# A change to a kernel

A Trainium2 kernel in Tile. Each change is traced through the code before it is run; then its result is given, and at the end why.

## The inputs

From the reference program:

~~~python
D_MODEL = 1024
BATCH = 1
SEQ = 512
DEPTH = 1
CHUNK = 64
Q_BLOCK = 128
FOX_HEADS = 8
FOX_HEAD_DIM = 64
FOX_WIDTH = FOX_HEADS * FOX_HEAD_DIM
MLSTM_HEADS = 4
MLSTM_INNER = D_MODEL
MLSTM_V_DIM = MLSTM_INNER // MLSTM_HEADS
MLSTM_QK_DIM = MLSTM_V_DIM // 2
CONV_WIDTH = 4
D_FF = -(-(8 * D_MODEL) // (3 * 256)) * 256
FOX_FORGET_BIAS = 3.0
MLSTM_FORGET_BIAS = 3.0
LN_EPS = 1e-5
IN_SPLITS = (FOX_WIDTH, FOX_WIDTH, FOX_WIDTH, FOX_HEADS,
             MLSTM_INNER, MLSTM_INNER, MLSTM_HEADS, MLSTM_HEADS, MLSTM_INNER,
             D_MODEL, D_MODEL)
D_IN = sum(IN_SPLITS)
kernel_name = "hybrid_fox_mlstm_adaln_deepnorm_block"
_first_inputs = setup_inputs
_narrow_inputs = setup_inputs
~~~

The reference program's inputs, by name, type and shape:

~~~text
x: float32 [1, 512, 1024]
c: float32 [1, 1024]
w_ada: float32 [1, 1024, 6144]
b_ada: float32 [1, 6144]
w_in: float32 [1, 1024, 6672]
b_in: float32 [1, 6672]
conv_w: float32 [1, 4, 1024]
conv_b: float32 [1, 1024]
w_mq: float32 [1, 4, 256, 128]
w_mk: float32 [1, 4, 256, 128]
mh_norm_g: float32 [1, 1024]
w_pa: float32 [1, 512, 1024]
w_pb: float32 [1, 1024, 1024]
w_out: float32 [1, 1024, 1024]
ln1_g: float32 [1, 1024]
ln1_b: float32 [1, 1024]
w_ffn_in: float32 [1, 1024, 5632]
w_ffn_down: float32 [1, 2816, 1024]
ln2_g: float32 [1, 1024]
ln2_b: float32 [1, 1024]
~~~

## The kernel

This version passes the check below. Parts that the changes do not touch are left out, as marked.

~~~python
import math
from contextlib import ExitStack
import concourse.bass as bass
import concourse.tile as tile
from concourse import bass_utils, mybir
from concourse._compat import with_exitstack
F32 = mybir.dt.float32
F32R = mybir.dt.float32r
BF16 = mybir.dt.bfloat16
AF = mybir.ActivationFunctionType
ALU = mybir.AluOpType
PSUM = bass.MemoryType.PSUM
DRAM = bass.MemoryType.DRAM
P = 128
D = 1024
S = 512
KT = 8
TB = 4
DFF = 2816
FT = DFF // P
NH = 8
MH = 4
QK_OFF = {"fq": 0, "fk": 512, "mu": 1544, "mo": 3600, "ga": 4624, "gb": 5648}
FM_BIAS = {"fq": 0, "fk": 4, "mu": 8, "mo": 16, "ga": 24, "gb": 32}
GV = 528
GVH = 264
EPS = 1e-5
# ... lines 28 to 34 stand in the diff
    out = [("start", k) for k in range(KT)]
    out += [("gv", j) for j in range(4)]
    def mu(h):
        return [("mu", 2 * h), ("mu", 2 * h + 1)]
    def mvqk(h):
        return [("mv", 2 * h), ("mv", 2 * h + 1), ("mqk", h)]
    out += mvqk(0)
    out += [("fq", 2), ("fk", 2)]
    out += mu(1) + mvqk(1)
# ... lines 44 to 57 left out
    out += [("wo", k) for k in range(KT)]
    for f in range(FT):
        out += [("fg", f), ("fu", f)]
    for q in range(4):
        out += [("dn", q * 6 + j) for j in range(6)]
    return out
def chunk_width(key):
    n, i = key
    if n == "start":
        return len(START) * P
    if n == "gv":
        return 2 * GV
    if n == "mqk":
        return 512
    if n == "pa":
        return 512
    if n == "dn" and i % 6 == 5:
# ... lines 75 to 81 stand in the diff
    V, A, G, T = nc.vector, nc.scalar, nc.gpsimd, nc.tensor
    const = ctx.enter_context(tc.tile_pool(name="const", bufs=1))
    dram = ctx.enter_context(tc.tile_pool(name="dram", bufs=1, space=DRAM))
# ... lines 85 to 103 stand in the diff
    conv_b = colt[:, 120:128]
# ... lines 105 to 111 stand in the diff
    o = 0
    for key in PLAN:
        offs[key] = o
# ... lines 115 to 124 stand in the diff
        st["dma"] = nc.sync.dma_start(raw[:, :w], wpk[offs[key]:offs[key] + P * w].rearrange("(p w) -> p w", p=P))
# ... lines 126 to 136 stand in the diff
            emit_chunk(st["n"])
            st["n"] += 1
    def get(key, ahead=AHEAD):
        prefetch(key, ahead)
        return st["tiles"].pop(key)
    def mm3(ps, lhs, rhs, first, last, pin=False):
        lh, ll = lhs
        rh, rl = rhs
        m = T.matmul(ps, lh, rh, start=first, stop=False)
        if pin:
            tc.keep_in_program_order(m)
        T.matmul(ps, lh, rl, start=False, stop=False)
        T.matmul(ps, ll, rh, start=False, stop=last)
    def split(hi, lo, src):
# ... lines 151 to 156 stand in the diff
            V.bn_stats(stt[:, h, :], src[:, h * 512:(h + 1) * 512])
        return stt
    def ln_finish(stt):
        mv = small.tile([P, 2], F32, tag="lnmv", name="lnmv")
        V.bn_aggr(mv, stt)
        rs = small.tile([P, 1], F32, tag="lnrs", name="lnrs")
        V.tensor_scalar(rs, mv[:, 1:2], EPS, None, ALU.add)
        G.tensor_tensor(rs, rs, mhalf, ALU.pow)
        return mv[:, 0:1], rs
    def nmr(mu_, rs):
        t = small.tile([P, 1], F32, tag="nmr", name="nmr")
        V.tensor_scalar(t, mu_, rs, -1.0, ALU.mult, ALU.mult)
        return t
    def after(ins, prev):
        tc.add_manual_dep(ins.ins, prev.ins.name, mybir.DependencyInfo(mybir.DependencyClass.NoSync, mybir.DependencyReason.DATA), reason="issue order")
        return ins
    def scope(**kw):
        e = ExitStack()
        return e, e.enter_context(tc.tile_pool(**kw))
    h_s, hp = scope(name="hp", bufs=1)
    hhi = hp.tile([P, KT, S], F32R, name="hhi")
    hlo = hp.tile([P, KT, S], F32R, name="hlo")
# ... lines 179 to 184 stand in the diff
    def s_tile(name):
        return ps.tile([P, S], F32, tag="s", name=name)
    def tr_tile(name):
        return ps.tile([P, S], F32, tag="tr", name=name)
    def o_tile(name):
        return ps.tile([P, S], F32, tag="o", name=name)
    rot = {"i": 0}
# ... lines 192 to 198 stand in the diff
        e = bg["e"]
        bg["e"] += 1
        pool = xs if e < 16 and e % 4 >= 2 else adap
        wt = pool.tile([P, VW], F32, tag="adaw", name=f"adaw{e}", bufs=2)[:, 0:D]
        tc.keep_in_program_order(nc.sync.dma_start(wt, wada[e]))
        return e, wt
    def ada_reduce(e, wt, pin=False):
        t = small.tile([P, 1], F32, tag="adas", name=f"adas{e}")
        r_ = V.tensor_tensor_reduce(wt, wt, cb, 1.0, 0.0, ALU.mult, ALU.add, t)
# ... lines 208 to 213 stand in the diff
    ks = {}
    qs = {}
    mup = {}
    def evac_fm(name, b, ps):
        bc = FM_BIAS[name] + b
        bias = b_in[:, bc:bc + 1]
        halves = (slice(0, 64), slice(64, 128))
        if name == "fq":
            for hh in range(2):
                own, oth = halves[hh], halves[1 - hh]
                th = fox.tile([P, S], F32R, tag=f"qh{hh}", name=f"qh{hh}_{b}")
                tl = fox.tile([P, S], F32R, tag=f"ql{hh}", name=f"ql{hh}_{b}")
                A.activation(th[own, :], ps[own, :], AF.Identity, bias=bias[own])
                V.scalar_tensor_tensor(tl[own, :], ps[own, :], bias[own], th[own, :].bitcast(F32), ALU.add, ALU.subtract)
                nc.gpsimd.dma_start(th[oth, :], th[own, :])
                nc.gpsimd.dma_start(tl[oth, :], tl[own, :])
                qs[2 * b + hh] = (th, tl)
        elif name == "fk":
            for hh in range(2):
                own, oth = halves[hh], halves[1 - hh]
                t = fox.tile([P, S], F32R, tag=f"k{hh}", name=f"k{hh}_{b}")
                A.activation(t[own, :], ps[own, :], AF.Identity, bias=bias[own])
                V.scalar_tensor_tensor(t[oth, :], ps[own, :], bias[own], t[own, :].bitcast(F32), ALU.add, ALU.subtract)
                ks[2 * b + hh] = t
        elif name == "mu":
            t = mla.tile([P, S + 3], F32, tag="mup", name=f"mup{b}", bufs=3)
            G.memset(t[:, 0:3], 0.0)
            A.activation(t[:, 3:], ps, AF.Identity, bias=b_in[:, bc:bc + 1])
            mup[b] = t
        elif name == "mo":
# ... lines 244 to 247 left out
            A.activation(t, ps, AF.Tanh, bias=halfc[:, bc:bc + 1], scale=0.5)
            V.tensor_scalar(t, t, 1.0, halfc[:, 40 + b:41 + b], ALU.add, ALU.mult)
            return t
    xs_s, xs = scope(name="xs", bufs=4)
    crow = xs.tile([1, D], F32, name="crow", bufs=1)
    nc.sync.dma_start(crow, c.rearrange("(a d) -> a d", a=1))
    xts = []
    for tb in range(TB):
        xt = xs.tile([P, D], F32, tag="xt", name=f"xt{tb}")
        tc.keep_in_program_order(nc.sync.dma_start(xt, x[tb * P:(tb + 1) * P, :]))
        xts.append(xt)
    aw = [ada_load(), ada_load()]
    tc.keep_in_program_order(nc.sync.dma_start(colt, cols))
    for hf in range(2):
        s_ = slice(hf * S, hf * S + S)
# ... lines 263 to 301 stand in the diff
    V.tensor_scalar(halfc[:, 0:40], b_in, 0.5, None, ALU.mult)
    V.tensor_scalar(halfc[:, 40:48], mh_g, 0.5, None, ALU.mult)
# ... lines 304 to 309 stand in the diff
        return hhi[:, k, sl], hlo[:, k, sl]
    def gemm_fm(name, b):
        hi, lo = get((name, b))
        if name in ("ga", "gb") and b > 1:
            for _ in range(3):
                ada_block()
        ps = acc_tile(f"{name}{b}")
        for k in range(KT):
            s_ = slice(k * P, (k + 1) * P)
            mm3(ps, (hi[:, s_], lo[:, s_]), hk(k), k == 0, k == KT - 1)
            if k in (3, KT - 1):
# ... lines 321 to 324 left out
    def fill(n):
        while n > 0 and queue:
            try:
                next(queue[0])
                n -= 1
            except StopIteration:
                queue.pop(0)
    def drain():
        fill(10 ** 6)
    gvt = [fox.tile([P, GVH], F32, tag="pT", name=f"gvt{i}") for i in range(2)]
    for i in range(2):
        after(nc.sync.dma_start(gvt[i], gvb[i * GVH:(i + 1) * GVH].partition_broadcast(P)), st["dma"])
    mvt = {0: fox.tile([P, S], F32, tag="mvt", name="mvt0", bufs=1)}
    after(nc.sync.dma_start(mvt[0], mvb[0:S].partition_broadcast(P)), st["dma"])
    gpre = fox.tile([P, TB, 16], F32, name="gpre", bufs=1)
    v = fox.tile([P, TB, 512], F32, tag="v", name="v", bufs=1)
    gvw = [get(("gv", j), ahead=0) for j in range(4)]
    gv_bank = (acc_tile, acc_tile, s_tile, s_tile, acc_tile, acc_tile, o_tile, o_tile)
    def gv_half(hf, *tbs_):
        pg = {tb: gv_bank[hf * TB + tb](f"gv{hf}{tb}") for tb in tbs_}
        for j in range(4):
            hi, lo = gvw[j]
# ... lines 347 to 350 left out
        for tb in tbs_:
# ... lines 352 to 356 left out
    for tb in range(TB):
# ... lines 358 to 363 left out
    A.activation(g1_, g1_, AF.Exp, scale=-1.0)
    gate_act = A.activation(g1_, g1_, AF.Ln, bias=1.0)
    V.scalar_tensor_tensor(lf, gpre[:, :, 0:12], 0.0, g1_, ALU.min, ALU.subtract)
    for tb in range(2, TB):
# ... lines 368 to 381 left out
    for tb in range(TB):
# ... lines 383 to 391 left out
    for tb in range(TB):
# ... lines 393 to 395 left out
    A.activation(em, em, AF.Exp, scale=-1.0)
    nM = fox.tile([4, S], F32, tag="pT", name="nM")
# ... lines 398 to 400 left out
    def conv(b):
# ... lines 402 to 407 left out
        A.activation(th, xc, AF.Tanh, scale=0.5)
# ... lines 409 to 411 left out
        hi = mla.tile([P, S], F32R, tag="uhi", name=f"uhi{b}")
        lo = mla.tile([P, S], F32R, tag="ulo", name=f"ulo{b}")
# ... lines 414 to 424 left out
        A.activation(t, gemm_done.pop((name, f)), AF.Tanh, bias=halfc[:, bc:bc + 1], scale=0.5)
# ... lines 426 to 437 left out
    def prep(h):
# ... lines 439 to 443 left out
        for tb in range(TB):
            ps = acc_tile(f"mv{h}_{tb}")
            for k in range(KT):
                hi, lo = (w0, w1)[k // 4]
                s_ = slice((k % 4) * 256, (k % 4) * 256 + 256)
                mm3(ps[:, :256], hk(k, slice(tb * P, (tb + 1) * P)), (hi[:, s_], lo[:, s_]), k == 0, k == KT - 1)
            vt = mla.tile([P, 256], F32, tag="th", name=f"vt{h}_{tb}", bufs=1)
            V.tensor_tensor(vt, ps[:, :256], mvt[h // 2][:, (h % 2) * 256:(h % 2) * 256 + 256], ALU.add)
            split(vh[:, tb, 0:256], vl[:, tb, 0:256], vt)
            yield
        vx[h] = (vh, vl)
        hi, lo = get(("mqk", h))
        for i, dst in ((0, mq), (1, mk)):
            ps = acc_tile(f"mqk{h}_{i}")
            for k in range(2):
                s_ = slice((i * 2 + k) * P, (i * 2 + k + 1) * P)
                uh, ul = us[2 * h + k]
                mm3(ps, (hi[:, s_], lo[:, s_]), (uh, ul), k == 0, k == 1)
            t = mla.tile([P, S], F32, tag=f"qk{i}", name=f"qk{i}_{h}")
            A.copy(t, ps)
            dst[h] = t
        yield
    def fox_scores(h):
        fb = fox.tile([P, S], F32, tag="fb", name=f"fb{h}")
        nc.scalar.dma_start(fb, rowd[4 + h:5 + h, :].rearrange("a s -> (a s)").partition_broadcast(P))
        qh, ql = qs[h]
        kt = ks[h]
        Ps = []
        for qb in range(TB):
            n = (qb + 1) * P
            m = max(n, 256)
            ps = s_tile(f"fs{h}_{qb}")
            T.matmul(ps[:, :m], qh[:, qb * P:n], kt[:, :m], start=True, stop=False)
            T.matmul(ps[:, :m], ql[:, qb * P:n], kt[:, :m], start=False, stop=False)
            T.matmul(ps[:, qb * P:n], identb, maskb, start=False, stop=True)
            L = fox.tile([P, n], F32, tag=f"L{qb}", name=f"L{h}_{qb}")
            mx = small.tile([P, 1], F32, tag="mx", name=f"mx{h}_{qb}")
            V.tensor_tensor_reduce(L, ps[:, :n], fb[:, :n], -0.125, 3.0e38, ALU.add, ALU.min, mx)
            sm = small.tile([P, 1], F32, tag="sm", name=f"sm{h}_{qb}")
            A.activation(L, L, AF.Exp, bias=mx, scale=-1.0, accum_out=sm)
            V.reciprocal(sm, sm)
# ... lines 485 to 524 stand in the diff
    hm = hmp.tile([P, KT, S], F32, name="hm")
    mlb_s, mlb = scope(name="mlb", bufs=2, side="right")
    mvt[1] = mlb.tile([P, S], F32, tag="mvt", name="mvt1", bufs=1)
    nc.sync.dma_start(mvt[1], mvb[S:D].partition_broadcast(P))
    SSC = 0.25 * 128 ** -0.5
    def ml_scores(h):
        nb = mlb.tile([P, S], F32, tag="nb", name=f"nb{h}")
        nc.scalar.dma_start(nb, rowd[h:h + 1, :].rearrange("a s -> (a s)").partition_broadcast(P))
        Ws = []
        for j in range(TB):
            n = S - j * P
            E = mlb.tile([P, n], F32, tag="E", name=f"E{h}_{j}")
            A.activation(E, nb[:, j * P:], AF.Exp, bias=gc[:, j, h:h + 1])
            G.affine_select(out=E[:, 0:P], in_=E[:, 0:P], pattern=[[1, P]], compare_op=ALU.is_ge, fill=0.0, base=0, channel_multiplier=-1)
            ps = s_tile(f"ms{h}_{j}")
            T.matmul(ps[:, :n], mk[h][:, j * P:(j + 1) * P], mq[h][:, j * P:], start=True, stop=True)
            V.scalar_tensor_tensor(E, ps[:, :n], SSC, E, ALU.mult, ALU.mult)
            Eh = mlb.tile([P, n], F32R, tag=f"Eh{j}", name=f"Eh{h}_{j}")
            El = mlb.tile([P, n], F32R, tag=f"El{j}", name=f"El{h}_{j}")
            split(Eh, El, E)
            Ws.append((Eh, El))
        return Ws
    def ml_num(h, tb, Ws):
        po = o_tile(f"mn{h}_{tb}")
        for j in range(tb + 1):
            s_ = slice((tb - j) * P, (tb - j + 1) * P)
            mm3(po[:, 0:258], [w[:, s_] for w in Ws[j]], [t[:, j, :] for t in vx[h]], j == 0, j == tb)
        stt = small.tile([P, 6], F32, tag="mst", name=f"mst{h}_{tb}")
        V.bn_stats(stt, po[:, 0:256])
        mv = small.tile([P, 2], F32, tag="mmv", name=f"mmv{h}_{tb}")
        V.bn_aggr(mv, stt)
        r = small.tile([P, 2], F32, tag="mr", name=f"mr{h}_{tb}")
        V.tensor_scalar(r[:, 0:1], po[:, 256:257], -1.0, em[:, tb, h:h + 1], ALU.mult, ALU.max)
        V.tensor_tensor(r[:, 0:1], po[:, 256:257], r[:, 0:1], ALU.max)
# ... lines 559 to 569 left out
    for h in range(MH):
        while h not in mk:
# ... lines 572 to 576 left out
        for tb in range(TB):
            fill(1)
            nxt = ml_num(h, tb + 1, Ws) if tb + 1 < TB else None
# ... lines 580 to 586 left out
        for i in range(2):
            b = 2 * h + i
            V.tensor_tensor(hm[:, b, :], tr[i], mot.pop(b), ALU.mult)
    drain()
    mlb_s.close()
    hml_s, hml = scope(name="hml", bufs=1, side="right")
    hmhi = [hml.tile([P, S], F32R, name=f"hmhi{b}") for b in range(KT)]
    hmlo = [hml.tile([P, S], F32R, name=f"hmlo{b}") for b in range(KT)]
    for b in range(KT):
        split(hmhi[b], hmlo[b], hm[:, b, :])
    def pb_block(f):
        pb = s_tile(f"pb{f}")
        hi, lo = get(("pb", f))
        for k in range(KT):
            s_ = slice(k * P, (k + 1) * P)
            mm3(pb, (hi[:, s_], lo[:, s_]), (hmhi[k], hmlo[k]), k == 0, k == KT - 1)
        tb_ = tbs.pop(f)
        V.scalar_tensor_tensor(tb_, tb_, 1.0, pb, ALU.add, ALU.mult)
        yt = tb_ if f > 0 else hml.tile([P, S], F32, tag="gb", name="y0", bufs=2)
        V.tensor_tensor(yt, tb_, tas.pop(f), ALU.add)
        return yt
    for f in range(KT):
        if f > 0:
            queue.extend([gate_unit("ga", f), gate_unit("gb", f)])
            drain()
        pa = s_tile(f"pa{f}")
        hi, lo = get(("pa", f))
        for k in range(4):
            s_ = slice(k * P, (k + 1) * P)
            mm3(pa, (hi[:, s_], lo[:, s_]), (atthi[:, k, :], attlo[:, k, :]), k == 0, k == 3)
        V.scalar_tensor_tensor(tas[f], tas[f], 1.0, pa, ALU.add, ALU.mult)
        if f > 0:
            yt = pb_block(f - 1)
# ... lines 620 to 625 stand in the diff
    split(yhi[:, KT - 1, :], ylo[:, KT - 1, :], pb_block(KT - 1))
    while bg["e"] < 48:
        ada_block()
    V.tensor_scalar(sc2p, mods[:, 24:32], 1.0, None, ALU.add)
    V.tensor_scalar(mods[:, 16:24], mods[:, 16:24], 0.5, None, ALU.mult)
    grow = dram.tile([2, 8, P], F32, name="grow")
    for i, c0 in ((0, 16), (1, 40)):
        pg = tr_tile(f"pg{i}")
        T.transpose(pg[0:8, 0:P], mods[:, c0:c0 + 8], ident)
        gt = small.tile([8, P], F32, tag="gt", name=f"gt{i}", bufs=1)
        V.tensor_copy(gt, pg[0:8, 0:P])
        nc.sync.dma_start(grow[i], gt)
    hml_s.close()
    hm_s.close()
    mix_s.close()
    x1_s, x1p = scope(name="x1p", bufs=1, side="right")
    xz = [x1p.tile([P, D], F32, name=f"xz{tb}") for tb in range(TB)]
# ... lines 643 to 648 stand in the diff
    ws = [get(("wo", k), ahead=0) for k in range(4)]
    nc.sync.dma_start(g1b, grow[0].rearrange("a b -> (a b)").partition_broadcast(P))
    nc.sync.dma_start(xz[0], x[0:P, :])
    ws += [get(("wo", k), ahead=0) for k in range(4, KT)]
    after(nc.sync.dma_start(l1g, lnp[0].partition_broadcast(P)), st["dma"])
    after(nc.sync.dma_start(l1b, lnp[1].partition_broadcast(P)), st["dma"])
    for tb in range(1, TB):
        after(nc.sync.dma_start(xz[tb], x[tb * P:(tb + 1) * P, :]), st["dma"])
    zst = [small.tile([P, 2, 6], F32, tag="zst", name=f"zst{tb}") for tb in range(TB)]
    def resid1(tb, half, ps):
        s_ = slice(half * S, half * S + S)
        t = lnq.tile([P, S], F32, tag="zt", name=f"zt{half}{tb}", bufs=2)
        V.tensor_tensor(t, ps, g1b[:, s_], ALU.mult)
        V.scalar_tensor_tensor(xz[tb][:, s_], xz[tb][:, s_], ALPHA, t, ALU.mult, ALU.add)
        V.bn_stats(zst[tb][:, half, :], xz[tb][:, s_])
    def wo_mm(ps, half, k, tb, first, last, pin):
        hi, lo = ws[k]
        s_ = slice(half * S, half * S + S)
        ts_ = slice(tb * P, (tb + 1) * P)
        mm3(ps, (yhi[:, k, ts_], ylo[:, k, ts_]), (hi[:, s_], lo[:, s_]), first, last, pin)
    wops, seen = {}, {}
    def wo_seg(half, tb, ks_):
        if (half, tb) not in wops:
            wops[(half, tb)] = acc2(f"wo{half}{tb}")
        for k in ks_:
            n = seen.get((half, tb), 0)
            wo_mm(wops[(half, tb)], half, k, tb, n == 0, n == KT - 1, k == ks_[0])
            seen[(half, tb)] = n + 1
    xhs = {}
    def ln1_a(tb):
        mu_, rs = ln_finish(zst[tb])
        V.scalar_tensor_tensor(xz[tb], xz[tb], mu_, l1g, ALU.subtract, ALU.mult)
        V.scalar_tensor_tensor(xz[tb], xz[tb], rs, l1b, ALU.mult, ALU.add)
        mu_, rs = ln_finish(ln_stats(xz[tb]))
        xh = lnq.tile([P, D], F32, tag="xh", name=f"xh{tb}")
        A.activation(xh, xz[tb], AF.Identity, bias=nmr(mu_, rs), scale=rs)
        xhs[tb] = xh
# ... lines 686 to 692 stand in the diff
                T.transpose(pt[:, i * P:(i + 1) * P], xh[:, (g * 4 + i) * P:(g * 4 + i + 1) * P], ident)
            for i in range(4):
                d = g * 4 + i
                s_ = slice(i * P, (i + 1) * P)
                sh, sc = mods[:, 32 + d:33 + d], sc2p[:, d:d + 1]
                A.activation(h32[:, d, :] if tb < TB - 1 else hhi[:, d, ts_], pt[:, s_], AF.Identity, bias=sh, scale=sc)
                if tb == TB - 1:
# ... lines 700 to 708 stand in the diff
    wo_seg(0, 1, lo4)
    wo_seg(0, 0, hi4)
    resid1(0, 0, wops[(0, 0)])
    wo_seg(1, 0, hi4)
    resid1(0, 1, wops[(1, 0)])
    ln1_a(0)
    wo_seg(0, 1, hi4)
    resid1(1, 0, wops[(0, 1)])
    wo_seg(1, 1, all8)
    resid1(1, 1, wops[(1, 1)])
    ln1_a(1)
    wo_seg(0, 2, all8)
    resid1(2, 0, wops[(0, 2)])
    ln1_b(0)
    wo_seg(1, 2, all8)
    resid1(2, 1, wops[(1, 2)])
    ln1_a(2)
    wo_seg(0, 3, lo4)
# ... lines 727 to 791 stand in the diff
        s_ = slice((k % 4) * 256, (k % 4) * 256 + 256)
        ts_ = slice(tb * P, (tb + 1) * P)
# ... lines 794 to 800 stand in the diff
    for q in range(4):
        pss = [acc2(f"dn{q}{tb}") for tb in range(TB)]
        kl = FT if q < 3 else 8
# ... lines 804 to 809 stand in the diff
            ws = [get(("dn", q * 6 + j), ahead=0) for j in range(2, 6)]
        for tb in range(TB):
            for k in range(kl, FT):
                dn_mm(pss[tb], k, tb, ws[k // 4 - 2])
            resid2(tb, q, pss[tb])
            if q < 3:
                continue
            mu_, rs = ln_finish(dst_[tb])
            for hf in range(2):
                s_ = slice(hf * S, hf * S + S)
                V.scalar_tensor_tensor(xz[tb][:, s_], xz[tb][:, s_], mu_, l2g[:, s_], ALU.subtract, ALU.mult)
                V.scalar_tensor_tensor(xz[tb][:, s_], xz[tb][:, s_], rs, l2b[:, s_], ALU.mult, ALU.add)
                nc.sync.dma_start(out[tb * P:(tb + 1) * P, s_], xz[tb][:, s_])
    f_s.close()
    a_s.close()
    x1_s.close()
def _layout(inp):
# ... lines 827 to 836 left out
    def chunk(key):
        n, i = key
        if n == "start":
            return np.concatenate([w_in[i * P:(i + 1) * P, QK_OFF[m] + b * P:QK_OFF[m] + (b + 1) * P] for m, b in START], axis=1)
        if n == "gv":
            return rows(wgv, 2 * i, 2 * i + 2, 0, GV)
        if n in QK_OFF:
            return fm(w_in, QK_OFF[n] + i * P)
        if n == "mv":
            c0 = 2568 + (i // 2) * 256
            return rows(w_in, (i % 2) * 4, (i % 2) * 4 + 4, c0, c0 + 256)
        if n == "mqk":
            return np.concatenate([fm(f["w_mq"][i], 0), fm(f["w_mk"][i], 0)], axis=1)
        if n == "pa":
            return fm(f["w_pa"], i * P)
        if n == "pb":
            return fm(f["w_pb"], i * P)
        if n == "wo":
            return rows(f["w_out"], i, i + 1, 0, D)
        if n == "fg":
            return fm(f["w_ffn_in"], i * P)
        if n == "fu":
            return fm(f["w_ffn_in"], DFF + i * P)
        q, j = divmod(i, 6)
        return rows(f["w_ffn_down"], 4 * j, min(4 * j + 4, FT), q * 256, q * 256 + 256)
    parts = []
    for key in PLAN:
# ... lines 864 to 866 left out
    wpk = np.concatenate(parts)
    order = [b for k in range(8) for b in (8 + k, k)] + list(range(16, 24)) + list(range(32, 40)) + list(range(24, 32)) + list(range(40, 48))
# ... lines 869 to 882 left out
def kernel(**inputs):
# ... lines 884 to 888 left out
    for name in _INS:
        a = np.ascontiguousarray(laid[name])
        arrays[f"in_{name}_dram"] = a
        args.append(nc.dram_tensor(f"in_{name}_dram", a.shape, mybir.dt.from_np(a.dtype), kind="ExternalInput").ap())
    args.append(nc.dram_tensor("out_0_dram", (S, D), F32, kind="ExternalOutput").ap())
# ... lines 894 to 897 left out
~~~

## The check

Each version is built for the chip and then run in the instruction-level simulator with its race detector on. The run must end, and the outputs must be finite and agree with the reference within bounds. A version can fail by a data race, a semaphore race, a deadlock, NaN or inf, wrong values, a read of memory that it has not written, or a refusal by the build. The simulator fills memory that was never written with NaN and refuses most reads of bytes that still belong to an earlier tile. Tile gives a tile its slot at its first write; tiles of one tag take their slots in the order in which the code first writes them, while other ready work may be reordered; a deadlock over slots is found when the kernel is built.

## Change 1, to the kernel above

~~~diff
--- before.py
+++ after.py
@@ -28,7 +28,7 @@
 ALPHA = 2.0 ** 0.25
 NEG = -1.0e30
 CW = 1056
-WW = 1064
+CS = 1088
 VW = TB * 258
 START = [("mu", 0), ("mu", 1), ("fq", 0), ("fk", 0), ("fq", 1), ("fk", 1)]
 def plan():
@@ -75,7 +75,8 @@
         return 512
     return 1024
 PLAN = plan()
-POOL_LO = [("start", k) for k in range(KT)] + [("fg", 0), ("fu", 0), ("fg", 1), ("fu", 1)]
+POOL_LO = [("start", 0)]
+LATE_LO = [(n, f) for f in range(3) for n in ("fg", "fu")]
 @with_exitstack
 def block_kernel(ctx, tc, x, c, wada, wpk, cols, gvb, mvb, lnp, out):
     nc = tc.nc
@@ -85,19 +86,12 @@
     ident = const.tile([P, P], F32, name="ident")
     G.memset(ident, 0.0)
     G.affine_select(out=ident, in_=ident, pattern=[[-1, P]], compare_op=ALU.not_equal, fill=1.0, base=0, channel_multiplier=1)
-    tri = const.tile([P, P], F32, name="tri")
-    G.memset(tri, 1.0)
-    G.affine_select(out=tri, in_=tri, pattern=[[1, P]], compare_op=ALU.is_ge, fill=0.0, base=0, channel_multiplier=-1)
     ones = const.tile([P, P], F32, name="ones")
     G.memset(ones, 1.0)
-    identb = const.tile([P, P], BF16, name="identb")
-    G.tensor_copy(identb, ident)
-    maskb = const.tile([P, P], BF16, name="maskb")
-    G.memset(maskb, 0.0)
-    G.affine_select(out=maskb, in_=maskb, pattern=[[-1, P]], compare_op=ALU.is_ge, fill=NEG, base=0, channel_multiplier=1)
     mhalf = const.tile([P, 1], F32, name="mhalf")
     G.memset(mhalf, -0.5)
     colt = const.tile([P, cols.shape[1]], F32, name="colt")
+    const.tile([P, 32], F32, name="padC")
     b_ada = colt[:, 0:48]
     b_in = colt[:, 48:88]
     conv_w = colt[:, 88:120]
@@ -105,7 +99,6 @@
     mh_g = colt[:, 128:136]
     halfc = const.tile([P, 48], F32, name="halfc")
     mods = const.tile([P, 48], F32, name="mods")
-    sc1p = const.tile([P, 8], F32, name="sc1p")
     sc2p = const.tile([P, 8], F32, name="sc2p")
     stp = ctx.enter_context(tc.tile_pool(name="stp", bufs=4))
     offs = {}
@@ -115,10 +108,14 @@
         o += P * chunk_width(key)
     st = {"n": 0, "tiles": {}, "resident": {}}
     AHEAD = 3
+    def w_off(key):
+        if key[0] in ("gv", "mv") or key in (("fg", 0), ("fu", 0), ("fg", 1), ("fu", 1)):
+            return 0
+        return 16
     def emit_chunk(i):
         key = PLAN[i]
         w = chunk_width(key)
-        if key in (("wo", 6), ("wo", 7)):
+        if key in (("wo", 6), ("wo", 7), ("fu", 1), ("fg", 2)):
             raw = adap.tile([P, VW], F32, tag="adaw", name=f"raw{i}", bufs=2)
         else:
             raw = stp.tile([P, CW], F32, tag="raw", name=f"raw{i}", bufs=3)
@@ -126,11 +123,18 @@
         if key in st["resident"]:
             hi, lo = st["resident"][key]
         else:
-            hi = stp.tile([P, WW], F32R, tag="whi", name=f"whi{i}")
-            lo = stp.tile([P, WW], F32R, tag="wlo", name=f"wlo{i}")
+            hi, lo = (stp.tile([P, CS], F32R, tag=t_, name=f"{t_}{i}")[:, w_off(key):w_off(key) + w] for t_ in ("whi", "wlo"))
         st["hi"] = A.copy(hi[:, :w], raw[:, :w])
-        (G if key in POOL_LO else V).tensor_tensor(lo[:, :w], raw[:, :w], hi[:, :w].bitcast(F32), ALU.subtract)
+        if key in LATE_LO:
+            late.append((lo[:, :w], raw[:, :w], hi[:, :w]))
+        else:
+            (G if key in POOL_LO else V).tensor_tensor(lo[:, :w], raw[:, :w], hi[:, :w].bitcast(F32), ALU.subtract)
         st["tiles"][key] = (hi, lo)
+    late = []
+    def late_lo(n):
+        for _ in range(n):
+            lo, raw, hi = late.pop(0)
+            V.tensor_tensor(lo, raw, hi.bitcast(F32), ALU.subtract)
     def prefetch(key, ahead):
         i = PLAN.index(key)
         while st["n"] < min(len(PLAN), i + 1 + ahead):
@@ -151,6 +155,7 @@
         A.copy(hi, src)
         V.tensor_tensor(lo, src, hi.bitcast(F32), ALU.subtract)
     small = ctx.enter_context(tc.tile_pool(name="small", bufs=4))
+    small.tile([P, 32], F32, name="padS", bufs=1)
     def ln_stats(src):
         stt = small.tile([P, 2, 6], F32, tag="lnst", name="lnst")
         for h in range(2):
@@ -179,6 +184,7 @@
     mix_s, mix = scope(name="mix", bufs=1, side="right")
     atthi = mix.tile([P, 4, S], F32R, name="atthi")
     attlo = mix.tile([P, 4, S], F32R, name="attlo")
+    mix.tile([P, 16], F32, name="padM")
     ps = ctx.enter_context(tc.tile_pool(name="ps", bufs=2, space=PSUM))
     def acc_tile(name):
         return ps.tile([P, S], F32, tag="acc", name=name)
@@ -192,7 +198,7 @@
     def acc2(name):
         rot["i"] += 1
         return (acc_tile, s_tile, o_tile)[rot["i"] % 3](name)
-    cb = const.tile([P, D], F32, name="cb")
+    cb = mix.tile([P, D], F32, name="cb")
     bg = {"e": 0}
     ada_s, adap = scope(name="ada", bufs=2)
     def ada_load():
@@ -208,6 +214,12 @@
         if pin:
             tc.keep_in_program_order(r_)
         V.tensor_tensor(mods[:, e:e + 1], t, b_ada[:, e:e + 1], ALU.add)
+    def ada_pair(*loads):
+        t = small.tile([P, 2], F32, tag="adap", name=f"adap{loads[0][0]}", bufs=2)
+        for j, (_, wt) in enumerate(loads):
+            V.tensor_tensor_reduce(wt, wt, cb, 1.0, 0.0, ALU.mult, ALU.add, t[:, j:j + 1])
+        e = loads[0][0]
+        V.tensor_tensor(mods[:, e:e + 2], t, b_ada[:, e:e + 2], ALU.add)
     def ada_block():
         if bg["e"] < 48:
             ada_reduce(*ada_load())
@@ -263,39 +275,38 @@
         pc = tr_tile(f"pc{hf}")
         T.matmul(pc, ones[0:1, :], crow[:, s_], start=True, stop=True)
         A.activation(cb[:, s_], pc, AF.Silu)
+    G.tensor_scalar(b_ada[:, 0:16:2], b_ada[:, 0:16:2], 1.0, None, ALU.add)
     for tb in range(TB):
         xt = xts[tb]
-        mu_, rs = ln_finish(ln_stats(xt))
-        if tb == 3:
-            ada_reduce(*aw[0], True)
-        if tb == 1:
-            V.tensor_scalar(xt, xt, mu_, rs, ALU.subtract, ALU.mult)
-        else:
-            tc.keep_in_program_order(A.activation(xt, xt, AF.Identity, bias=nmr(mu_, rs), scale=rs))
-    ada_reduce(*aw[1], True)
+        mv = small.tile([P, 2], F32, tag="lnmv", name=f"xmv{tb}")
+        V.bn_aggr(mv, ln_stats(xt))
+        rs = small.tile([P, 1], F32, tag="lnrs", name=f"xrs{tb}")
+        G.tensor_scalar(rs, mv[:, 1:2], EPS, None, ALU.add)
+        pw = G.tensor_tensor(rs, rs, mhalf, ALU.pow)
+        nm = small.tile([P, 1], F32, tag="nmr", name=f"xnm{tb}")
+        G.tensor_scalar(nm, mv[:, 0:1], rs, -1.0, ALU.mult, ALU.mult)
+        tc.keep_in_program_order(A.activation(xt, xt, AF.Identity, bias=nm, scale=rs))
     accs = [(acc_tile, s_tile, o_tile)[i // 2](f"st_{n}{b}") for i, (n, b) in enumerate(START)]
     def xtr(k):
         pt = tr_tile(f"xtr{k}")
         for tb in range(TB):
             T.transpose(pt[:, tb * P:(tb + 1) * P], xts[tb][:, k * P:(k + 1) * P], ident)
         return pt
+    ada_pair(*aw)
     pts = [xtr(0)]
     for k in range(KT):
         if k > 0:
-            ada_block()
-            ada_block()
+            ada_pair(ada_load(), ada_load())
         hi, lo = get(("start", k), ahead=0)
         if k + 1 < KT:
             pts.append(xtr(k + 1))
         pt = pts[k]
-        V.tensor_scalar(sc1p[:, k:k + 1], mods[:, 2 * k:2 * k + 1], 1.0, None, ALU.add)
-        A.activation(hhi[:, k, :], pt, AF.Identity, bias=mods[:, 2 * k + 1:2 * k + 2], scale=sc1p[:, k:k + 1])
+        sc, sh = mods[:, 2 * k:2 * k + 1], mods[:, 2 * k + 1:2 * k + 2]
+        A.activation(hhi[:, k, :], pt, AF.Identity, bias=sh, scale=sc)
         ht = xs.tile([P, S], F32, tag="ht", name=f"ht{k}", bufs=2)
-        ht0 = A.activation(ht, pt, AF.Identity, bias=mods[:, 2 * k + 1:2 * k + 2], scale=sc1p[:, k:k + 1])
+        A.activation(ht, pt, AF.Identity, bias=sh, scale=sc)
         V.tensor_tensor(hlo[:, k, :], ht, hhi[:, k, :].bitcast(F32), ALU.subtract)
         prefetch(("start", k), 1 if k < KT - 1 else 3)
-        if k == 0:
-            after(st["hi"], ht0)
         for i in range(len(START)):
             s_ = slice(i * P, (i + 1) * P)
             mm3(accs[i], (hi[:, s_], lo[:, s_]), (hhi[:, k, :], hlo[:, k, :]), k == 0, k == KT - 1)
@@ -304,6 +315,14 @@
     xs_s.close()
     mla_s, mla = scope(name="mla", bufs=2)
     fox_s, fox = scope(name="fox", bufs=2, side="right")
+    tri = fox.tile([P, P], F32, name="tri", bufs=1)
+    G.memset(tri, 1.0)
+    G.affine_select(out=tri, in_=tri, pattern=[[1, P]], compare_op=ALU.is_ge, fill=0.0, base=0, channel_multiplier=-1)
+    identb = fox.tile([P, P], BF16, name="identb", bufs=1)
+    G.tensor_copy(identb, ident)
+    maskb = fox.tile([P, P], BF16, name="maskb", bufs=1)
+    G.memset(maskb, 0.0)
+    G.affine_select(out=maskb, in_=maskb, pattern=[[-1, P]], compare_op=ALU.is_ge, fill=NEG, base=0, channel_multiplier=1)
     for i, (n, b) in enumerate(START):
         evac_fm(n, b, accs[i])
     def hk(k, sl=slice(0, S)):
@@ -485,40 +504,41 @@
             A.activation(L, L, AF.Copy, scale=sm)
             Ps.append(L)
         return Ps
-    def fox_out(h, Ps, po):
-        hh = h % 2
+    def fox_out(p, Ps, po):
         for kb in range(TB):
             n = S - kb * P
-            pt = tr_tile(f"ft{h}_{kb}")
-            for qb in range(kb, TB):
-                T.transpose(pt[:, (qb - kb) * P:(qb - kb + 1) * P], Ps[qb][:, kb * P:(kb + 1) * P], ident)
-            pT = fox.tile([P, S], F32, tag="pT", name=f"pT{h}_{kb}")
-            A.copy(pT[:, :n], pt[:, :n])
-            if kb == 1:
+            pTs = {}
+            for hh in (1, 0):
+                h = 2 * p + hh
+                pt = tr_tile(f"ft{h}_{kb}")
+                for qb in range(kb, TB):
+                    T.transpose(pt[:, (qb - kb) * P:(qb - kb + 1) * P], Ps[hh][qb][:, kb * P:(kb + 1) * P], ident)
+                pT = fox.tile([P, S], F32, tag="pT", name=f"pT{h}_{kb}")
+                A.copy(pT[:, :n], pt[:, :n])
+                pTs[hh] = pT
+            if kb in (0, 2):
                 fill(1)
-            T.matmul(po[hh * 64:(hh + 1) * 64, kb * P:S], v[:, kb, h * 64:(h + 1) * 64], pT[:, :n], start=kb == 0, stop=kb == TB - 1)
+            for hh in range(2):
+                h = 2 * p + hh
+                m = T.matmul(po[hh * 64:(hh + 1) * 64, kb * P:S], v[:, kb, h * 64:(h + 1) * 64], pTs[hh][:, :n], start=kb == 0, stop=kb == TB - 1)
+                if hh:
+                    tc.keep_in_program_order(m)
     mot = {}
     queue += [prep_u(0), prep(0), fm_unit("fq", 2), fm_unit("fk", 2), prep_u(1), prep(1)]
     queue += [fm_unit("fq", 3), fm_unit("fk", 3), prep_u(2), fm_unit("mo", 0), fm_unit("mo", 1), fm_unit("mu", 6), fm_unit("mu", 7)]
     fill(2)
-    pend = fox_scores(0)
-    po = None
-    for h in range(NH):
+    for p in range(NH // 2):
+        Ps = []
+        for h in (2 * p, 2 * p + 1):
+            while h not in ks:
+                fill(1)
+            Ps.append(fox_scores(h))
+            fill(1)
         fill(1)
-        nxt = None
-        if h + 1 < NH:
-            while h + 1 not in ks:
-                fill(1)
-            nxt = fox_scores(h + 1)
-        fill(1)
-        if h % 2 == 0:
-            po = o_tile(f"fo{h}")
-        fox_out(h, pend, po)
-        if h % 2:
-            p = h // 2
-            A.copy(atthi[:, p, :], po)
-            V.tensor_tensor(attlo[:, p, :], po, atthi[:, p, :].bitcast(F32), ALU.subtract)
-        pend = nxt
+        po = o_tile(f"fo{p}")
+        fox_out(p, Ps, po)
+        A.copy(atthi[:, p, :], po)
+        V.tensor_tensor(attlo[:, p, :], po, atthi[:, p, :].bitcast(F32), ALU.subtract)
     drain()
     fox_s.close()
     hm_s, hmp = scope(name="hmp", bufs=1, side="right")
@@ -620,6 +640,7 @@
             if f == 1:
                 mla_s.close()
                 y_s, yp = scope(name="yp", bufs=1)
+                yp.tile([P, 48], F32, name="padY")
                 yhi = yp.tile([P, KT, S], F32R, name="yhi")
                 ylo = yp.tile([P, KT, S], F32R, name="ylo")
             split(yhi[:, f - 1, :], ylo[:, f - 1, :], yt)
@@ -643,6 +664,7 @@
     ln_s, lnq = scope(name="lnq", bufs=1, side="right")
     for k in range(4, KT):
         st["resident"][("wo", k)] = tuple(lnq.tile([P, D], F32R, tag=f"wr{n}{k}", name=f"wo{n}{k}") for n in ("h", "l"))
+    lnq.tile([P, 16], F32, name="padL")
     g1b = lnq.tile([P, D], F32, name="g1b")
     l1g = lnq.tile([P, D], F32, name="l1g")
     l1b = lnq.tile([P, D], F32, name="l1b")
@@ -686,7 +708,8 @@
     def ln1_b(tb):
         xh = xhs.pop(tb)
         ts_ = slice(tb * P, (tb + 1) * P)
-        h32 = lnq.tile([P, KT, P], F32, tag="h32", name=f"h32{tb}")
+        h32 = lnq.tile([P, KT, P], F32, tag="h32", name=f"h32{tb}", bufs=3)
+        h32s[tb] = h32
         for g in range(2):
             pt = tr_tile(f"h2t{tb}{g}")
             for i in range(4):
@@ -700,9 +723,24 @@
                     V.tensor_scalar(h32[:, d, :], pt[:, s_], sc, sh, ALU.mult, ALU.add)
             if tb == TB - 1:
                 ds_ = slice(g * 4, g * 4 + 4)
-                V.tensor_tensor(hlo[:, ds_, ts_], h32[:, ds_, :], hhi[:, ds_, ts_].bitcast(F32), ALU.subtract)
+                st["hlo3"] = V.tensor_tensor(hlo[:, ds_, ts_], h32[:, ds_, :], hhi[:, ds_, ts_].bitcast(F32), ALU.subtract)
         if tb < TB - 1:
             split(hhi[:, :, ts_], hlo[:, :, ts_], h32)
+    h32s = {}
+    def build_t(a, b):
+        ts_ = slice(a * P, (a + 1) * P)
+        b11, b21 = h32s[a][:, 0:4, :], h32s[a][:, 4:8, :]
+        b12, b22 = h32s[b][:, 0:4, :], h32s[b][:, 4:8, :]
+        tt = [stp.tile([P, CW], F32, tag="raw", name=f"tt{i}_{a}", bufs=3) for i in range(2)]
+        t = [tt[i // 2][:, (i % 2) * S:(i % 2) * S + S].rearrange("p (k t) -> p k t", k=4) for i in range(4)]
+        t0 = V.tensor_tensor(t[0], b11, b12, ALU.subtract)
+        after(t0, st["hlo3"])
+        V.scalar_tensor_tensor(t[1], b22, -1.0, t[0], ALU.mult, ALU.subtract)
+        V.tensor_tensor(t[2], b22, b12, ALU.subtract)
+        V.scalar_tensor_tensor(t[3], b21, -1.0, t[1], ALU.mult, ALU.subtract)
+        for i in range(4):
+            A.copy(thi[:, i, :, ts_], t[i])
+            V.tensor_tensor(tlo[:, i, :, ts_], t[i], thi[:, i, :, ts_].bitcast(F32), ALU.subtract)
     lo4, hi4, all8 = range(4), range(4, KT), range(KT)
     wo_seg(0, 0, lo4)
     wo_seg(1, 0, lo4)
@@ -727,65 +765,167 @@
     ln1_b(1)
     wo_seg(1, 3, lo4)
     NF0 = 3
-    first = []
     for k, key in enumerate((("fg", 2), ("fu", 2))):
         st["resident"][key] = tuple(lnq.tile([P, D], F32R, tag=f"wr{n}{4 + k}", name=f"f{n}{k}") for n in ("h", "l"))
-    for f in range(NF0):
-        with tc.high_priority():
-            w_ = get(("fg", f), ahead=0), get(("fu", f), ahead=0)
-        first.append((*w_, acc2(f"fg{f}"), acc2(f"fu{f}")))
+    with tc.high_priority():
+        fw = [get(key, ahead=0) for key in LATE_LO[:5]]
     wo_seg(0, 3, hi4)
     resid1(3, 0, wops[(0, 3)])
     wo_seg(1, 3, hi4)
     resid1(3, 1, wops[(1, 3)])
     ln1_a(3)
+    late_lo(1)
+    fw.append(get(("fu", 2), ahead=0))
+    first = [(fw[2 * f], fw[2 * f + 1], acc2(f"fg{f}"), acc2(f"fu{f}")) for f in range(NF0)]
     def ffn_mm(ps, w, sl, pin=False, ks_=range(KT)):
         hi, lo = w
         for k in ks_:
             s_ = slice(k * P, (k + 1) * P)
             mm3(ps[:, sl], (hi[:, s_], lo[:, s_]), hk(k, sl), k == 0, k == KT - 1, pin and k == ks_[0])
-    for f, (wg, wu, pg, pu) in enumerate(first):
-        ffn_mm(pg, wg, slice(0, 256), True, lo4)
-        if f == 2:
-            ln1_b(3)
-        ffn_mm(pg, wg, slice(0, 256), True, hi4)
-        ffn_mm(pu, wu, slice(0, 256), True)
-        if f == 0:
-            ln1_b(2)
+    raws = {}
+    def chunk(n, f, half):
+        o_ = offs[(n, f)]
+        return wpk[o_:o_ + P * D].rearrange("(p w) -> p w", p=P)[:, half * S:half * S + S]
+    def load_pair(f):
+        if f >= FT:
+            return
+        g = stp.tile([P, CW], F32, tag="raw", name=f"rawg{f}", bufs=3)[:, 0:D]
+        nc.sync.dma_start(g, wpk[offs[("fg", f)]:offs[("fg", f)] + P * D].rearrange("(p w) -> p w", p=P))
+        w = tp.tile([P, 3 * S], F32, tag="raw", name=f"raws{f}", bufs=2)
+        s1, s3, u2 = (w[:, i * S:(i + 1) * S] for i in range(3))
+        for d in (s1, s3):
+            nc.sync.dma_start(d, chunk("fu", f, 0))
+        nc.sync.dma_start(u2, chunk("fu", f, 1))
+        nc.gpsimd.dma_start(s1, chunk("fu", f, 1), accum_op=ALU.add)
+        nc.gpsimd.dma_start(s3, chunk("fg", f, 0), accum_op=ALU.add)
+        raws[f] = (g, w)
+    def ffn_pass(f, i):
+        for w, p_ in ((first[f][0], first[f][2]), (first[f][1], first[f][3])):
+            for k in range(KT):
+                m = T.matmul(p_[:, 0:256], w[i // 2][:, k * P:(k + 1) * P], hk(k, slice(0, 256))[i % 2], start=i == 0 and k == 0, stop=i == 2 and k == KT - 1)
+                if k == 0:
+                    tc.keep_in_program_order(m)
+    ffn_pass(0, 0)
+    ffn_pass(1, 0)
+    late_lo(1)
+    ffn_pass(0, 1)
+    ln1_b(2)
+    ffn_pass(1, 1)
+    late_lo(2)
+    ffn_pass(0, 2)
+    ffn_pass(2, 0)
+    ffn_pass(1, 2)
+    ln1_b(3)
+    late_lo(2)
+    ffn_pass(2, 1)
+    ffn_pass(2, 2)
+    y_s.close()
+    ada_s.close()
+    tp_s, tp = scope(name="tp", bufs=1)
+    thi = tp.tile([P, 4, 4, 256], F32R, name="thi")
+    tlo = tp.tile([P, 4, 4, 256], F32R, name="tlo")
+    build_t(0, 2)
+    build_t(1, 3)
+    load_pair(NF0)
+    load_pair(NF0 + 1)
     for wg, wu, pg, pu in first:
         ffn_mm(pg, wg, slice(256, 512))
         ffn_mm(pu, wu, slice(256, 512))
     ln_s.close()
-    y_s.close()
-    ada_s.close()
+    NHI = NF0
     a_s, ap_ = scope(name="ap", bufs=1, side="right")
-    ahi = [ap_.tile([P, S], F32R, name=f"ahi{f}") for f in range(FT)]
-    alo = [ap_.tile([P, S], F32R, name=f"alo{f}") for f in range(FT)]
+    ahi, alo = ([ap_.tile([P, S], F32R, name=f"a{n}{f}") for f in range(NHI)] for n in ("h", "l"))
+    ap_.tile([P, 32], F32, name="padA")
+    af = {f: ap_.tile([P, S], F32, name=f"af{f}") for f in range(NHI, FT)}
     ft_s, ftp = scope(name="ftp", bufs=2)
-    def ffn_out(f, pg, pu):
-        t = ftp.tile([P, S], F32, tag="sg", name=f"sg{f}")
+    for f, (_, _, pg, pu) in enumerate(first):
+        t = ftp.tile([P, 7, 256], F32, tag="r", name=f"at{f}", bufs=1).rearrange("p a t -> p (a t)")[:, 0:S]
         A.activation(t, pg, AF.Silu)
         V.tensor_tensor(t, t, pu, ALU.mult)
         split(ahi[f], alo[f], t)
-    for f, (_, _, pg, pu) in enumerate(first):
-        ffn_out(f, pg, pu)
+    HB = 256
+    def unit_src(f, u):
+        g, w = raws[f]
+        if u == "g":
+            return g
+        if u == "s13":
+            return w[:, 0:D]
+        if u == "u2":
+            return w[:, D:]
+        t = ftp.tile([P, D], F32, tag="s24", name=f"s24_{f}", bufs=1)
+        V.tensor_tensor(t[:, 0:S], w[:, 0:S], g[:, 0:S], ALU.add)
+        V.tensor_tensor(t[:, S:], t[:, 0:S], g[:, S:], ALU.add)
+        return t
+    order = []
     for f in range(NF0, FT):
-        wg = get(("fg", f))
-        pg = acc2(f"fg{f}")
-        ffn_mm(pg, wg, slice(0, S))
-        wu = get(("fu", f))
-        pu = acc2(f"fu{f}")
-        ffn_mm(pu, wu, slice(0, S))
-        ffn_out(f, pg, pu)
+        three = [(f, "g"), (f, "s13"), (f, "s24")]
+        order += ([] if (f - NF0) % 2 else three) + [(f, "u2")] + (three if (f - NF0) % 2 else [])
+    made, un = {}, {"n": 0, "tile": 0, "t": None}
+    def make_units(tile):
+        while un["n"] < len(order):
+            f, u = order[un["n"]]
+            second = u == "u2" and (f - NF0) % 2 == 1
+            if not second and un["tile"] > tile + 3:
+                return
+            un["n"] += 1
+            if not second:
+                un["t"] = [stp.tile([P, CS], F32R, tag=t_, name=f"{t_}u{un['n']}") for t_ in ("whi", "wlo")]
+                un["tile"] += 1
+            s_ = slice(S, D) if second else slice(0, S if u == "u2" else D)
+            hi, lo = (t_[:, s_] for t_ in un["t"])
+            split(hi, lo, unit_src(f, u))
+            made[(f, u)] = (hi, lo, un["tile"] - 1)
+    def prod(f, u, half, b, ps):
+        if (f, u) not in made:
+            make_units(un["tile"] - 3)
+        hi, lo, tile = made[(f, u)]
+        make_units(tile)
+        for k in range(4):
+            s_ = slice(half * S + k * P, half * S + (k + 1) * P)
+            if b[0] == "t":
+                r = [t_[:, int(b[1]) - 1, k, :] for t_ in (thi, tlo)]
+            else:
+                kk, ts_ = (int(b[1]) - 1) * 4 + k, slice((int(b[2]) - 1) * HB, int(b[2]) * HB)
+                r = hk(kk, ts_)
+            mm3(ps, (hi[:, s_], lo[:, s_]), r, k == 0, k == 3, k == 0)
+    for f in range(NF0, FT):
+        b1, b26, b57, b34 = s_tile(f"p1_{f}"), acc_tile(f"p26_{f}"), o_tile(f"p57_{f}"), tr_tile(f"p34_{f}")
+        h1, h2 = slice(0, HB), slice(HB, S)
+        r = ftp.tile([P, 7, HB], F32, tag="r", name=f"r{f}", bufs=1)
+        p1 = ftp.tile([P, 1, HB], F32, tag="p1", name=f"p1s{f}")
+        prods = {"g": [(0, "b11", b1[:, h1]), (1, "b21", b26[:, h1])],
+                 "s13": [(0, "t1", b57[:, h1]), (1, "t3", b57[:, h2])],
+                 "s24": [(0, "t2", b26[:, h2]), (1, "b22", b34[:, h1])],
+                 "u2": [(0, "t4", b34[:, h2])]}
+        def two(ps):
+            return ps.rearrange("p (a t) -> p a t", a=2)
+        for u in ("g", "s13", "s24", "u2") if (f - NF0) % 2 == 0 else ("u2", "g", "s13", "s24"):
+            for half, b, ps_ in prods[u]:
+                prod(f, u, half, b, ps_)
+                if b == "b11":
+                    A.copy(p1[:, 0, :], ps_)
+        V.tensor_tensor(r[:, 0:3:2, :], two(b26), p1.to_broadcast([P, 2, HB]), ALU.add)
+        V.tensor_tensor(r[:, 3:5, :], two(b57), r[:, 2:3, :].to_broadcast([P, 2, HB]), ALU.add)
+        V.tensor_tensor(r[:, 1:6:4, :], two(b34), r[:, 3:5, :], ALU.add)
+        V.tensor_tensor(r[:, 6, :], b57[:, h1], r[:, 4, :], ALU.add)
+        A.activation(r[:, 0:2, :], r[:, 0:2, :], AF.Silu)
+        V.scalar_tensor_tensor(two(af[f]), r[:, 5:7, :], -1.0, r[:, 0:2, :], ALU.mult, ALU.mult)
+        load_pair(f + 2)
+    st["n"] = PLAN.index(("dn", 0))
+    prefetch(("dn", 0), AHEAD)
     ft_s.close()
+    tp_s.close()
     h_s.close()
     f_s, fin = scope(name="fin", bufs=1)
+    fin.tile([P, 48], F32, name="padF")
     g2b = fin.tile([P, D], F32, name="g2b")
     l2g = fin.tile([P, D], F32, name="l2g")
     l2b = fin.tile([P, D], F32, name="l2b")
     nc.sync.dma_start(g2b, grow[1].rearrange("a b -> (a b)").partition_broadcast(P))
     nc.sync.dma_start(l2g, lnp[2].partition_broadcast(P))
     nc.sync.dma_start(l2b, lnp[3].partition_broadcast(P))
+    for n, l in (("h", ahi), ("l", alo)):
+        l += [fin.tile([P, S], F32R, name=f"a{n}{f}") for f in range(NHI, FT)]
     dst_ = [fin.tile([P, 4, 6], F32, name=f"dst{tb}") for tb in range(TB)]
     def dn_mm(ps, k, tb, w):
         hi, lo = w
@@ -794,7 +934,7 @@
         mm3(ps[:, 0:256], (ahi[k][:, ts_], alo[k][:, ts_]), (hi[:, s_], lo[:, s_]), k == 0, k == FT - 1)
     def resid2(tb, q, ps):
         s_ = slice(q * 256, q * 256 + 256)
-        t = fin.tile([P, 256], F32, tag="zt", name=f"dzt{q}{tb}", bufs=4)
+        t = fin.tile([P, 256], F32, tag="zt", name=f"dzt{q}{tb}", bufs=2)
         V.tensor_tensor(t, ps[:, 0:256], g2b[:, s_], ALU.mult)
         V.scalar_tensor_tensor(xz[tb][:, s_], xz[tb][:, s_], ALPHA, t, ALU.mult, ALU.add)
         V.bn_stats(dst_[tb][:, q, :], xz[tb][:, s_])
@@ -804,6 +944,9 @@
         for k in range(kl):
             if k % 4 == 0:
                 w = get(("dn", q * 6 + k // 4))
+            if q == 0:
+                for f in (range(NHI, 8) if k == 0 else range(k + 7, min(k + 8, FT))):
+                    split(ahi[f], alo[f], af[f])
             for tb in range(TB):
                 dn_mm(pss[tb], k, tb, w)
         if q == 3:
~~~

### Trace

1. The diff, hunk by hunk.
 - `WW` becomes `CS = 1088`. `POOL_LO` shrinks and `LATE_LO` names six FFN chunks.
 - `tri`, `identb` and `maskb` move from `const` to `fox`; `cb` moves to `mix`; `sc1p` goes. Pad tiles are added.
 - `emit_chunk` slices weight tiles by `w_off`, sends two more chunks to tag `adaw`, and queues six low parts in `late`.
 - `ada_pair` writes two `mods` columns at once. The first layer norm moves partly to `G`, and 1.0 is added into `b_ada`.
 - `fox_out` handles a pair of heads.
 - `h32` becomes `bufs=3` and is kept in `h32s`. `st["hlo3"]` and `build_t` are new.
 - The first FFN blocks run in `ffn_pass`; the rest run a seven-product scheme with DMA accumulation, `make_units` and `prod`.
 - `ahi`/`alo` for f ≥ 3 move to `fin`, and `zt` drops to two buffers.

2. Weight slices. `w_off` gives 0 for gv (w = 1056) and mv (1024), else 16. The largest offset case is 16 + 1024 = 1040 ≤ 1088, so every slice is inside its tile.

3. Are scales still incremented once? `order` puts block 8+k at column 2k, and `b_ada[:, 0:16:2]` receives 1.0 before `ada_pair` adds `b_ada`. `sc = mods[:, 2k]` is then scale + 1, which is what `sc1p` held. GpSimd touches only SBUF here (`mv`, `rs`, `nm`, `b_ada`), so the no-PSUM rule is kept.

4. `fox_out`. Groups of the two heads are open together in `po`, on partitions 0–63 and 64–127. The Trainium skill's PSUM page makes the cleared zone the bank times the quadrants written, so head 1's `start` at kb = 0 leaves head 0's bits alone. Tag `pT` has two slots and each trip uses two, read before the next trip's copies finish claiming them. `tri`, `identb` and `maskb` are written before the matmuls that read them.

5. Late low parts. `LATE_LO` is fg0, fu0, fg1, fu1, fg2, fu2. The first five are fetched: raw slots hold fg0, fu0, fg1, and `adaw` holds fu1 and fg2. `late_lo(1)` frees fg0's raw tile, and only then is fu2 fetched. Later calls pop 1 + 2 + 2, giving six in all. Pass 1 of block 0 uses the right-hand low part; pass 2 uses weight low parts. `late_lo(1)` and `(2)` give fu0, fg1 and fu1 after fg0, so block 0's pass 2 has both its low parts. Block 2's arrive by the last `late_lo(2)`. This closes.

6. Does the seven-product algebra hold? With the up weights taken as negated, s1 = u1+u2 is −S1, `t[0] = b11−b12` is −T1, so their product is P5. `s24` first half is −S2 against `t[1] = −T2`, giving P6. The second half is S4 against b22, P3. s3 = u1+g1 with `t[2]` gives P7. u2 with `t[3] = T2−b21` gives −P4. Then r[0] = P1+P2, r[1] = P3+U4, r[5] = U3−P4, r[6] = P5+U3. The up half is negative, and `-1.0` in the last operation restores it. Values are right.

7. Shared banks. In `b26`, P2's group ends before P6's begins in trips of either order, because `prods` runs each product to its stop. A later `start` clears bits and not data, so finished halves survive. Each vector operation takes one PSUM operand. The accumulating DMAs are on gpsimd, which is where accumulation is allowed, and Tile orders them behind the sync loads that write the same bytes.

8. The `h32` slots. Line `h32 = lnq.tile([P, KT, P], F32, tag="h32", name=f"h32{tb}", bufs=3)` gives three slots. `ln1_b` is called for tb = 0, 1, 2 and 3, so four tiles share them. Tiles 0, 1 and 2 take slots 0, 1 and 2. Does tile 3 need a slot? At tb = 3 the ScalarE activation writes `hhi` instead, but `V.tensor_scalar(h32[:, d, :], pt[:, s_], sc, sh, ...)` writes `h32`, and the `hlo` subtraction reads it. It does need one.

9. When is any slot released? A release waits for all accessors of its tile. `split(hhi, hlo, h32)` is no longer the last: `build_t(0, 2)` reads `h32s[0]` and `h32s[2]`, and `build_t(1, 3)` reads `h32s[1]` and `h32s[3]`. Both calls stand after `ln1_b(3)`. So tile 3's first write waits for a read in `build_t`.

10. Might the scheduler move `build_t(0, 2)` ahead of `ln1_b(3)`? Its data, tiles 0 and 2, would allow it. But `t0 = V.tensor_tensor(t[0], b11, b12, ...)` is followed by `after(t0, st["hlo3"])`. By then `st["hlo3"]` holds the g = 1 subtraction of `ln1_b(3)`, which reads tile 3. The edge is NoSync, yet it fixes order on VectorE, a strict FIFO.

11. The cycle: tile 3's first write needs a slot; slots 0 and 2 need `build_t(0, 2)`'s reads; `t0` must follow `hlo3`; `hlo3` reads tile 3. Could another access free tile 0 or tile 2 without `t0`? Every release needs all accessors, and tile 0's include `t0`, as do tile 2's (`b12`). Could slot 1 serve? Tile 1 is read by the `t0` of `build_t(1, 3)`, which carries the same edge and also reads tile 3. No slot comes free.

12. Remaining places, briefly. `tt` takes two of three raw slots after all six late parts are done. `make_units` keeps at most four weight tiles live, matching `bufs=4`. `fin` holds 2·19·2048 bytes of `ahi`/`alo` after `tp` and `h` close; the full space total cannot be formed from the printed lines.

13. The one fault found is the cycle of steps 8 to 11. It does not depend on the schedule: four `h32` tiles, three slots, and every holder ordered behind the fourth tile's reader. The slot search at build is expected to find it before anything is simulated, so the forecast is a deadlock.

Verdict before the run: it deadlocks (chance of passing: 4 in 100).

### Result

The version deadlocked.

~~~text
DeadlockException: Deadlock detected!
Tile raws5_5599 (needed by I-5600, InstDMACopy from kernel.py::797) is waiting for a slot of tag 'raw' of pool 'tp' (bufs=2); all of that tag's slots are held by raws3_5258, raws4_5266.
Tile h323_5158 (needed by I-5165, InstTensorScalarPtr from kernel.py::723) is waiting for a slot of tag 'h32' of pool 'lnq' (bufs=3); all of that tag's slots are held by h320_4818, h321_4900, h322_5071.
If the tiles on a line above must be live at the same time, raise bufs= for their tag or give some of them another tag.
  line 1037, in kernel: with tile.TileContext(nc, schedule_with_timeline_sim=True) as tc:
~~~

## Trying a fix

Steps 8 to 11 found this: h323 is the fourth tile, h320, h321 and h322 the three holders. The raws5 line, behind raws3 and raws4, is downstream. Tile 3 needs 4096 bytes elsewhere; tag wrh6 is free before ln1_b(3), whereas bufs=4 adds space beside tp.

~~~diff
--- before.py
+++ after.py
@@ -709,5 +709,5 @@
         xh = xhs.pop(tb)
         ts_ = slice(tb * P, (tb + 1) * P)
-        h32 = lnq.tile([P, KT, P], F32, tag="h32", name=f"h32{tb}", bufs=3)
+        h32 = lnq.tile([P, KT, P], F32, tag="h32" if tb < TB - 1 else "wrh6", name=f"h32{tb}", bufs=3 if tb < TB - 1 else 1)
         h32s[tb] = h32
         for g in range(2):
~~~

Tag wrh6 holds only wo6's high part, last read by wo_seg(1, 3, hi4), whose result ln1_b(3) needs anyway. Tile 3 therefore waits on nothing new, the edge to hlo3 stays, and both tiles are 4096 bytes, so no space is added. The raws5 wait should clear once the units of blocks 3 and 4 run. The remaining risk is a fault in the later FFN scheme that the deadlock hid. Chance of passing: 80 in 100.

The patched version passed the check.

The run confirms that `h323` can take tag `wrh6`: slots, space, races and values all pass in the check, though the patched version was not run on a chip. The `raws5` wait went too, with `bufs=2` unchanged. The patch cures the fault and gives up no part of the change; the edge to `hlo3` stays. Tile 3 now also waits for the last reads of wo6's high part, which its data already required.

## Why change 1 failed

Tile frees a slot only after all accessors of the tile in it, so a tile that waits for a slot needs at least one holder with no access ordered behind the waiting tile's own accesses. That a manual edge counts here as much as data follows from the code: `after(t0, st["hlo3"])` is what puts `build_t(0, 2)`, which does not read tile 3, behind tile 3. `build_t(1, 3)` is behind it by data as well, since it reads tile 3.

In the original kernel the default `bufs=1` was safe: each tile's last reader was the `split`, or for the last tile the `hlo` subtraction, and all of these came before the next tile's first write. No later call kept a tile.

On a chip. The build stops while the instructions are being ordered, so no program exists and nothing reaches a chip.

The trace in hindsight. The forecast was right. Steps 8 to 11 decided it, and they hold.

Step 2 is false in "`w_off` gives 0 for gv (w = 1056) and mv (1024), else 16": the code also returns 0 for fg0, fu0, fg1 and fu1. Its bound of 1040 ≤ 1088 stands.

The trace did not foresee the wait on tag `raw` of pool `tp`; it was downstream, since it went with a patch that left that tag alone. The space total that step 12 left unformed is settled for the patched version, which was built and passed.

To carry over. When a change keeps a rotating tile for a later reader, count the tiles of its tag against `bufs` and list the last reader of each. If every slot holder has an access that is ordered, by data or by a manual edge, behind any access of the next tile, the slots deadlock.
